# A change to a kernel

A Trainium2 kernel in Tile. Each change is traced through the code before it is run; then its result is given, and at the end why.

## The reference

~~~python
import jax, jax.numpy as jnp
from jax import lax
import numpy as np
D_MODEL = 2048
BATCH = 1
SEQ = 512
DEPTH = 1
DEC_BATCH = 8
DEC_SEQ = 8
PAST_LEN = 4096
PAGE_SIZE = 128
HEAD_DIM = 128
C_A = D_MODEL // 2
C_B = D_MODEL - C_A
H_A = C_A // HEAD_DIM
H_B = C_B // HEAD_DIM
CONV_A = 31
CHUNK = 128
FFN_CONV = 3
D_FF = ((8 * D_MODEL // 3 + 255) // 256) * 256
D_PLE = 256
EPS = 1e-6
kernel_name = "hybrid_conformer_gmlp_decoder_step"
def rmsnorm(x, g):
    x32 = x.astype(jnp.float32)
    y = x32 * lax.rsqrt(jnp.mean(x32 * x32, axis=-1, keepdims=True) + EPS)
    return (y * g.astype(jnp.float32)).astype(x.dtype)
def head_layernorm(x, n_heads, g, b):
    shp = x.shape
    xh = x.astype(jnp.float32).reshape(shp[:-1] + (n_heads, shp[-1] // n_heads))
    mu = jnp.mean(xh, axis=-1, keepdims=True)
    xc = xh - mu
    var = jnp.mean(xc * xc, axis=-1, keepdims=True)
    y = (xc * lax.rsqrt(var + EPS)).reshape(shp)
    return (y * g.astype(jnp.float32) + b.astype(jnp.float32)).astype(x.dtype)
def causal_dwconv(x_ext, w, bias):
    c = x_ext.shape[-1]
    out = lax.conv_general_dilated(
        x_ext, w[:, None, :].astype(x_ext.dtype), window_strides=(1,), padding='VALID',
        dimension_numbers=('NWC', 'WIO', 'NWC'), feature_group_count=c)
    return out + bias.astype(out.dtype)
def chunk_spatial_gate(u, v, w_s, b_s):
    bsz, t, c = v.shape
    lc = min(t, CHUNK)
    n = -(-t // lc)
    pad = n * lc - t
    vp = jnp.pad(v, ((0, 0), (0, pad), (0, 0))).reshape(bsz, n, lc, H_B, HEAD_DIM)
    mask = jnp.tril(jnp.ones((lc, lc), dtype=bool))
    w = jnp.where(mask, w_s[:, :lc, :lc], 0).astype(v.dtype)
    mixed = jnp.einsum('hts,bnshd->bnthd', w, vp)
    mixed = mixed + b_s[:, :lc].T.astype(v.dtype)[None, None, :, :, None]
    mixed = mixed.reshape(bsz, n * lc, c)[:, :t]
    return u * mixed
def layer(x, p, conv_hist, ffn_hist, g_mix, w_in, w_dw_a, b_dw_a, g_ln_a, b_ln_a,
          g_ln_v, b_ln_v, w_s, b_s, w_out, g_ffn, w_up, w_dw_f, b_dw_f, w_down,
          g_ple, w_ple_gate, w_ple_proj):
    t = x.shape[1]
    h = rmsnorm(x, g_mix)
    z = h @ w_in
    a_val = z[..., :C_A]
    a_gate = z[..., C_A:2 * C_A]
    u = z[..., 2 * C_A:2 * C_A + C_B]
    v = z[..., 2 * C_A + C_B:]
    a = a_val * jax.nn.sigmoid(a_gate)
    a_ext = jnp.concatenate([conv_hist.astype(a.dtype), a], axis=1)
    a_out = jax.nn.silu(head_layernorm(causal_dwconv(a_ext, w_dw_a, b_dw_a), H_A, g_ln_a, b_ln_a))
    new_conv_hist = a_ext[:, -(CONV_A - 1):]
    u = jax.nn.gelu(u)
    v_n = head_layernorm(jax.nn.gelu(v), H_B, g_ln_v, b_ln_v)
    b_out = chunk_spatial_gate(u, v_n, w_s, b_s)
    last_start = ((t - 1) // CHUNK) * CHUNK
    chunk_v = v_n[:, last_start:]
    x = x + jnp.concatenate([a_out, b_out], axis=-1) @ w_out
    up = rmsnorm(x, g_ffn) @ w_up
    up_ext = jnp.concatenate([ffn_hist.astype(up.dtype), up], axis=1)
    upc = causal_dwconv(up_ext, w_dw_f, b_dw_f)
    x = x + (jax.nn.silu(upc[..., :D_FF]) * upc[..., D_FF:]) @ w_down
    new_ffn_hist = up_ext[:, -(FFN_CONV - 1):]
    gate = jax.nn.sigmoid(rmsnorm(x, g_ple) @ w_ple_gate)
    x = x + gate * (p @ w_ple_proj)
    return x, new_conv_hist, new_ffn_hist, chunk_v
def setup_inputs(seed: int = 0) -> dict:
    key = jax.random.key(seed)
    ks = jax.random.split(key, 32)
    f32 = jnp.float32
    nrm = lambda k, shp, s: jax.random.normal(k, shp, f32) * s
    return {
        "x_prompt": nrm(ks[0], (BATCH, SEQ, D_MODEL), 1.0),
        "x_sample": nrm(ks[1], (DEC_BATCH, DEC_SEQ, D_MODEL), 1.0),
        "p_prompt": nrm(ks[2], (DEPTH, BATCH, SEQ, D_PLE), 1.0),
        "p_sample": nrm(ks[3], (DEPTH, DEC_BATCH, DEC_SEQ, D_PLE), 1.0),
        "state_conv_a": nrm(ks[4], (DEPTH, DEC_BATCH, CONV_A - 1, C_A), 0.5),
        "state_ffn_conv": nrm(ks[5], (DEPTH, DEC_BATCH, FFN_CONV - 1, 2 * D_FF), 1.0),
        "g_mix": 1.0 + nrm(ks[6], (DEPTH, D_MODEL), 0.1),
        "w_in": nrm(ks[7], (DEPTH, D_MODEL, 2 * C_A + 2 * C_B), D_MODEL ** -0.5),
        "w_dw_a": nrm(ks[8], (DEPTH, CONV_A, C_A), CONV_A ** -0.5),
        "b_dw_a": nrm(ks[9], (DEPTH, C_A), 0.02),
        "g_ln_a": 1.0 + nrm(ks[10], (DEPTH, C_A), 0.1),
        "b_ln_a": nrm(ks[11], (DEPTH, C_A), 0.02),
        "g_ln_v": 1.0 + nrm(ks[12], (DEPTH, C_B), 0.1),
        "b_ln_v": nrm(ks[13], (DEPTH, C_B), 0.02),
        "w_s": nrm(ks[14], (DEPTH, H_B, CHUNK, CHUNK), CHUNK ** -0.5),
        "b_s": nrm(ks[15], (DEPTH, H_B, CHUNK), 0.02),
        "w_out": nrm(ks[16], (DEPTH, C_A + C_B, D_MODEL), (C_A + C_B) ** -0.5),
        "g_ffn": 1.0 + nrm(ks[17], (DEPTH, D_MODEL), 0.1),
        "w_up": nrm(ks[18], (DEPTH, D_MODEL, 2 * D_FF), D_MODEL ** -0.5),
        "w_dw_f": nrm(ks[19], (DEPTH, FFN_CONV, 2 * D_FF), FFN_CONV ** -0.5),
        "b_dw_f": nrm(ks[20], (DEPTH, 2 * D_FF), 0.02),
        "w_down": nrm(ks[21], (DEPTH, D_FF, D_MODEL), D_FF ** -0.5),
        "g_ple": 1.0 + nrm(ks[22], (DEPTH, D_MODEL), 0.1),
        "w_ple_gate": nrm(ks[23], (DEPTH, D_MODEL, D_MODEL), D_MODEL ** -0.5),
        "w_ple_proj": nrm(ks[24], (DEPTH, D_PLE, D_MODEL), D_PLE ** -0.5),
        "g_final": 1.0 + nrm(ks[25], (D_MODEL,), 0.1),
    }
def reference(x_prompt, x_sample, p_prompt, p_sample, state_conv_a, state_ffn_conv,
              g_mix, w_in, w_dw_a, b_dw_a, g_ln_a, b_ln_a, g_ln_v, b_ln_v, w_s, b_s,
              w_out, g_ffn, w_up, w_dw_f, b_dw_f, w_down, g_ple, w_ple_gate, w_ple_proj,
              g_final):
    xp, xs = x_prompt, x_sample
    conv_p, conv_s, ffn_p, ffn_s, cv_p, cv_s = [], [], [], [], [], []
    for i in range(DEPTH):
        params = (g_mix[i], w_in[i], w_dw_a[i], b_dw_a[i], g_ln_a[i], b_ln_a[i],
                  g_ln_v[i], b_ln_v[i], w_s[i], b_s[i], w_out[i], g_ffn[i], w_up[i],
                  w_dw_f[i], b_dw_f[i], w_down[i], g_ple[i], w_ple_gate[i], w_ple_proj[i])
        hist_a0 = jnp.zeros((xp.shape[0], CONV_A - 1, C_A), xp.dtype)
        hist_f0 = jnp.zeros((xp.shape[0], FFN_CONV - 1, 2 * D_FF), xp.dtype)
        xp, ca, cf, cv = layer(xp, p_prompt[i], hist_a0, hist_f0, *params)
        conv_p.append(ca); ffn_p.append(cf); cv_p.append(cv)
        xs, ca, cf, cv = layer(xs, p_sample[i], state_conv_a[i], state_ffn_conv[i], *params)
        conv_s.append(ca); ffn_s.append(cf); cv_s.append(cv)
    y_prompt = rmsnorm(xp, g_final)
    y_sample = rmsnorm(xs, g_final)
    return (y_prompt, y_sample, jnp.stack(conv_p), jnp.stack(conv_s), jnp.stack(ffn_p),
            jnp.stack(ffn_s), jnp.stack(cv_p), jnp.stack(cv_s))
_drawn_inputs = setup_inputs
def setup_inputs(seed=0):
    import zlib
    import numpy as np
    out = dict(_drawn_inputs(seed))
    spreads = {}
    factors = {'b_dw_a': 3.487,
     'b_ln_a': 6.928,
     'b_ln_v': 2.774,
     'b_s': 5.907,
     'b_dw_f': 4.402,
     'g_ple': 3.654}
    for name, (base, spread) in spreads.items():
        noise = np.random.default_rng([zlib.crc32(name.encode()), seed]).standard_normal(out[name].shape)
        drawn = base * np.exp(spread * noise) if base else spread * noise
        out[name] = __import__('jax').numpy.asarray(drawn.astype(out[name].dtype))
    for name, factor in factors.items():
        out[name] = (out[name] * factor).astype(out[name].dtype)
    return out
~~~

## The kernel

This version passes the check below. Parts that the changes do not touch are left out, as marked.

~~~python
from collections import deque
from contextlib import ExitStack
import concourse.bass as bass
import concourse.tile as tile
from concourse import mybir
from concourse._compat import with_exitstack
F32 = mybir.dt.float32
F32R = mybir.dt.float32r
AF = mybir.ActivationFunctionType
ALU = mybir.AluOpType
PSUM = bass.MemoryType.PSUM
P = 128
D = 2048
KT = D // P
SEQ = 512
DB, DS = 8, 8
HT = 288
TOK = 2 * HT
NA = 8
NB = 8
TAPS = 31
HIST = TAPS - 1
DFF = 5632
NF = DFF // P
DPLE = 256
# ... lines 26 to 33 stand in the diff
        (True, ORDER[30:38]), (False, ORDER[38:])]
RATE_D = [1.6, 0.33, 0.33, 0.33, 0.33, 1.6]
RATE_E = 0.6
PAUSE = [1.5, 4.0, 2.0, 2.0, 2.0, 2.0]
HGRP = 6
PRODS = [1, 6, 5, 7, 2, 4, 3]
# ... lines 40 to 46 left out
UNIT = 8
SUB = 4
def plan():
    groups = []
    def add(phase, w, outs, ks):
        groups.append((phase, [(w, m) for m in outs], list(ks)))
    ks = range(KT)
    def gate(i):
        return NA + i
    def val(i):
        return i
    def vee(j):
        return 3 * NA + j
    def you(j):
        return 2 * NA + j
# ... lines 62 to 78 stand in the diff
    for m in range(KT):
        add("proj", "w_ple_proj", [m], range(DPLE // P))
    for j in range(NF):
        add("up", "w_up", [j, NF + j], ks)
    for c, (summed, js) in enumerate(DOWN):
        if summed:
# ... lines 85 to 95 left out
def weight_order():
    tiles, pieces = [], []
    for phase, outs, ks in plan():
        n = len(tiles)
        if phase in ("up", "gate"):
            (w, a), (_, b) = outs
# ... lines 102 to 107 stand in the diff
                tiles += [(w, k, m + 2 * pair + row) for pair in range(2) for k in ks[odd::2]]
            pieces += [(n // UNIT, prod, half) for prod in PRODS for half in range(2)]
        else:
            tiles += [(w, k, m) for k in ks for w, m in outs]
            for s in range(-(-n // SUB), -(-len(tiles) // SUB)):
                pieces.append((s * SUB // UNIT, s % 2))
# ... lines 114 to 116 left out
def trunk_kernel(ctx: ExitStack, tc: tile.TileContext, A, O):
    nc = tc.nc
    groups = plan()
    order, pieces = weight_order()
    n_w = len(order)
    pool = ctx.enter_context(tc.tile_pool(name="sb", bufs=1))
    psum = ctx.enter_context(tc.tile_pool(name="ps", bufs=1, space=PSUM))
    dram = ctx.enter_context(tc.tile_pool(name="dram", bufs=1, space=bass.MemoryType.DRAM))
    def tl(shape, tag, name, bufs=1, dt=F32):
        return pool.tile(shape, dt, tag=tag, name=name, bufs=bufs)
# ... lines 127 to 134 stand in the diff
    HOMES = deque(x for n in (2, 3, 4, 0, 1, 5, 6) for x in by_kind[n])
    STAGE = [HOMES.pop() for _ in range(6)]
    LAST_W, LAST_Y, B12 = [], [], []
    def load_unit(u):
        if u in raws or u * UNIT >= n_w:
            return
        t = tl([P, UNIT * P], "raw", f"raw{u}", bufs=5)
        if u == 0:
            tc.keep_in_program_order(nc.sync.dma_start(t[:, : SUB * P], A["wstream"][u][:, : SUB * P]))
            tc.keep_in_program_order(nc.sync.dma_start(t[:, SUB * P :], A["wstream"][u][:, SUB * P :]))
        elif u < 5:
            tc.keep_in_program_order(nc.sync.dma_start(t, A["wstream"][u]))
        else:
            nc.sync.dma_start(t, A["wstream"][u])
        raws[u] = t
# ... lines 150 to 153 left out
    def six(u, s, half, x, y, add):
        sums["x", half] = tl([P, SUB * P], *x)
        add(sums["x", half], quarter(u, 1, half), quarter(u, 2, half))
        summed_w[s] = sums["y", half] = tl([P, SUB * P], *y)
        add(summed_w[s], sums["x", half], quarter(u, 0, half))
    def add_up(s):
        if s in added or s >= len(pieces) or len(pieces[s]) == 2:
# ... lines 161 to 166 stand in the diff
        add = lambda out, a, b: nc.vector.tensor_tensor(out=out, in0=a, in1=b, op=ALU.add)
        if s in late_sums:
            with tc.issue_after(latest["l"]):
                six(u, s, half, x, y, add)
        elif prod == 6:
            six(u, s, half, x, y, add)
        if prod == 5:
            summed_w[s] = sums["x", half]
        if prod == 7:
            summed_w[s] = quarter(u, 1, half)
            add(summed_w[s], summed_w[s], quarter(u, 0, half))
        if prod == 4:
# ... lines 179 to 184 stand in the diff
        if phase == "gate" or phase == "up" and outs[0][1] < 3:
# ... lines 186 to 196 stand in the diff
            for a in range(4):
                load_unit(p[0] + a)
            src = raws[p[0]][:, p[1] * SUB * P : (p[1] + 1) * SUB * P]
        elif s in summed_w:
            src = summed_w[s]
        else:
            src = quarter(p[0], {1: 0, 2: 3, 4: 2}[p[1]], p[2])
# ... lines 204 to 219 left out
    at = {"tile": 0}
    def weights(i=None):
        n = at["tile"] if i is None else at["tile"] + i
        s = n // SUB
        for a in range(s, s + (4 if s >= 3 else 2)):
            prepare(a)
        if i is None:
            at["tile"] += 1
        h, l = parts[s]
        o = n % SUB * P
        return h[:, o : o + P], l[:, o : o + P]
    vec = tl([P, NVEC - KT], "vec", "vec")
    vec0 = tl([P, KT], "vec0", "vec0")
    nc.scalar.dma_start(vec0, A["vecs"][:, :KT])
    def v(name, i):
        if name == "g_mix":
            return vec0[:, i : i + 1]
        c = VEC[name] + i - KT
        return vec[:, c : c + 1]
    xh, xl = {}, {}
    def split_in(k, src, scale, tags=None):
        tags = tags or (f"xh{k}", f"xl{k}")
        h = tl([P, 2, HT], tags[0], f"xh{k}", dt=F32R)
        l = tl([P, 2, HT], tags[1], f"xl{k}", dt=F32R)
        if scale is None:
            nc.scalar.activation(h, src, AF.Copy)
            nc.vector.tensor_tensor(out=l, in0=src, in1=h.bitcast(F32), op=ALU.subtract)
        else:
            nc.scalar.activation(h, src, AF.Copy, scale=scale)
# ... lines 249 to 254 stand in the diff
            ss["t"] = tl([P, 2, HT], "ssq", "ssq")
            tc.keep_in_program_order(nc.scalar.activation(ss["t"], src, AF.Square))
        else:
            q = tl([P, 2, HT], tag, "sq") if tag else tmp("sq")
            tc.keep_in_program_order(nc.scalar.activation(q, src, AF.Square))
            nc.vector.tensor_tensor(out=ss["t"], in0=ss["t"], in1=q, op=ALU.add)
    def misc(shape, name):
        return psum.tile(shape, F32, tag="misc", name=name, bufs=2)
    def rms():
        r = tl([P, 2, HT], "r", "r")
        for h in range(2):
            ps = misc([P, HT], "rps")
# ... lines 267 to 273 left out
    x0, seen = {}, dram.tile([8, 16], F32, tag="seen", name="seen")
# ... lines 275 to 279 left out
    for what in flow:
        n = int(what[-1] if what[-2:-1] not in "1" else what[-2:])
        if what.startswith("after"):
            src = x0[n][:1, 0, :16] if what[-2] == "x" else raws[n][:1, UNIT * P - 16 :]
# ... lines 284 to 294 left out
    for _ in range(8):
# ... lines 296 to 299 left out
    nc.gpsimd.memset(ones_h, 1.0 / P)
    ones_r = tl([P, P], "ones_r", "ones_r", dt=F32R)
    nc.scalar.activation(ones_r, ones_h, AF.Copy)
    cen = tl([P, P], "cen", "cen")
    nc.gpsimd.memset(cen, -1.0 / P)
    nc.gpsimd.affine_select(out=cen, in_=cen, pattern=[[-1, P]], compare_op=ALU.not_equal,
# ... lines 306 to 336 stand in the diff
        f()
        state["credit"] -= cost
    def deal():
        state["credit"] += state["rate"]
        if chain:
            take(chain)
        while (urgent or todo) and state["credit"] > 0:
            take(urgent or todo)
        if not (urgent or todo):
            state["credit"] = min(state["credit"], 0.0)
    def settle(done):
        while not done():
            take(urgent or chain or todo)
        state["credit"] = max(state["credit"], 0.0)
    def halves(ap):
# ... lines 352 to 358 stand in the diff
        g = tmp(f"ag{i}")
        nc.vector.tensor_tensor(out=g, in0=z, in1=r["t"], op=ALU.mult)
        nc.scalar.activation(g, g, AF.Sigmoid)
        nc.vector.tensor_tensor(out=g, in0=g, in1=r["t"], op=ALU.mult)
        held["gate", i] = g
    def val_done(i, acc):
# ... lines 365 to 367 left out
        es = tl([P, DB, HIST + DS], "es", f"es{i}", bufs=3)
# ... lines 369 to 372 left out
        else:
            tc.keep_in_program_order(nc.gpsimd.dma_start(es[:, :, :HIST], A["histA"][i]))
        nc.vector.tensor_tensor(out=halves(ep[:, HIST:]), in0=acc[:, :, :256], in1=g[:, :, :256], op=ALU.mult)
        nc.vector.tensor_tensor(out=es[:, :, HIST:].rearrange("p (a b) c -> p a b c", a=2),
                                in0=seqs(acc[:, :, 256:HT]), in1=seqs(g[:, :, 256:HT]), op=ALU.mult)
        nc.gpsimd.dma_start(O["conv_a_prompt"][i], ep[:, SEQ:])
        nc.gpsimd.dma_start(O["conv_a_sample"][i], es[:, :, DS:])
# ... lines 380 to 403 stand in the diff
            h, l = scratch(0, "lnh", F32R), scratch(1, "lnl", F32R)
            nc.scalar.activation(h, src, AF.Copy)
            nc.vector.tensor_tensor(out=l, in0=src, in1=h.bitcast(F32), op=ALU.subtract)
            box["parts"] = (h, l)
        def summed(w, h, name):
            ps = misc([P, HT], name)
# ... lines 410 to 419 left out
        def spread():
            box["s"] = box["c"]
            for h in range(2):
                nc.scalar.activation(box["s"][:, h, :], summed(ones_r, h, "var"), AF.Sqrt, bias=eps_t)
        def norm(h):
            x, f = box["cc"][:, h, :], box["s"][:, h, :]
# ... lines 426 to 443 stand in the diff
        box = {}
        def norm():
            ps = misc([P, 4, P], "vps")
            pq = misc([DB * DS, P], "vpq")
            for c in range(4):
                nc.tensor.matmul(ps[:, c, :], gv[:, c * P : (c + 1) * P], cen, start=True, stop=True)
            nc.tensor.matmul(pq, gv[:, SEQ:], cen, start=True, stop=True)
            s = tl([P, 8], "vs", f"vs{j}", bufs=2)
            junk = tl([P, HT], "q", "junk", bufs=2)
            for c in range(4):
                nc.scalar.activation(junk[:, :P], ps[:, c, :], AF.Square, accum_out=s[:, c : c + 1])
            nc.scalar.activation(junk[: DB * DS, :P], pq, AF.Square, accum_out=s[: DB * DS, 4:5])
            for a in (s[:, :4], s[: DB * DS, 4:5]):
                nc.scalar.activation(a, a, AF.Sqrt, bias=eps_t[: a.shape[0]], scale=1.0 / P)
                nc.vector.reciprocal(a, a)
            vn = tl([P, 5, P], "vn", f"vn{j}", bufs=2)
            for c in range(4):
                nc.vector.scalar_tensor_tensor(out=vn[:, c, :], in0=ps[:, c, :], scalar=s[:, c : c + 1],
                                               in1=row("g_ln_v", j), op0=ALU.mult, op1=ALU.mult)
            vs = vn[: DB * DS, 4, :]
            nc.vector.scalar_tensor_tensor(out=vs, in0=pq, scalar=s[: DB * DS, 4:5],
                                           in1=row("g_ln_v", j)[: DB * DS], op0=ALU.mult, op1=ALU.mult)
            nc.vector.tensor_tensor(out=vn[:, :4, :], in0=vn[:, :4, :],
                                    in1=row("b_ln_v", j).unsqueeze(1).to_broadcast([P, 4, P]), op=ALU.add)
            nc.vector.tensor_tensor(out=vs, in0=vs, in1=row("b_ln_v", j)[: DB * DS], op=ALU.add)
            nc.gpsimd.dma_start(O["chunk_v_prompt"][:, j * P : (j + 1) * P], vn[:, 3, :])
            nc.gpsimd.dma_start(O["chunk_v_sample"][:, j * P : (j + 1) * P], vs)
            box["vn"] = vn
        held["vee", j] = (box, norm)
# ... lines 473 to 479 stand in the diff
            vn = box["vn"]
# ... lines 481 to 488 stand in the diff
                                    in0=ps.rearrange("p (a b) c -> p a b c", a=2),
# ... lines 490 to 499 stand in the diff
    x1_d = [dram.tile([P, 2, HT], F32, tag=f"x1d{m}", name=f"x1d{m}") for m in range(KT)]
    proj_d = [dram.tile([P, 2, HT], F32, tag=f"pjd{m}", name=f"pjd{m}") for m in range(KT)]
    hid_d = [dram.tile([P, 2, HT], F32, tag=f"hid{j}", name=f"hidd{j}") for j in range(NF)]
    up_d = {m: dram.tile([P, 2, HT], F32, tag=f"upd{m}", name=f"upd{m}") for j in LATER for m in (j, NF + j)}
    sums_x = []
# ... lines 505 to 512 left out
    def sum_steps(source, tags, name, into):
        box = {}
        def add_in():
            e, o = source()
            ta, tb = tmp(f"ta{name}"), tmp(f"tb{name}")
            nc.vector.tensor_tensor(out=ta[:, 0, :], in0=e[:, 0, :], in1=e[:, 1, :], op=ALU.subtract)
            nc.vector.tensor_tensor(out=ta[:, 1, :], in0=o[:, 1, :], in1=ta[:, 0, :], op=ALU.add)
            nc.vector.tensor_tensor(out=tb[:, 0, :], in0=e[:, 1, :], in1=o[:, 1, :], op=ALU.subtract)
            nc.vector.tensor_tensor(out=tb[:, 1, :], in0=o[:, 0, :], in1=ta[:, 1, :], op=ALU.subtract)
            box.update(e=e, o=o, ta=ta, tb=tb)
# ... lines 523 to 554 left out
    def conv_f(j, m, z):
        box = {}
        def scaled():
# ... lines 558 to 561 left out
            es = e[:, :80].rearrange("p (a b c) -> p a b c", a=2, c=10)
# ... lines 563 to 579 left out
    def hidden(j, done):
        def both():
# ... lines 582 to 612 left out
        hid[j] = (h, l)
# ... lines 614 to 626 left out
    def fetch_two(c, j):
        box = []
        def load():
            first = c == 1 and j[0] == DOWN[c][1][0]
# ... lines 631 to 634 left out
    def fetch_hidden(j):
        box = []
# ... lines 637 to 641 left out
    def sub(out, x, y):
        nc.vector.tensor_tensor(out=out, in0=x, in1=y, op=ALU.subtract)
    later = {}
    def down_four(c, ms):
        ones, sixes, fives = (psum.tile([P, 2, 512], F32, tag="acc", name=f"acc{c}_{ms[0]}_{n}", bufs=3)
                              for n in range(3))
        place = {1: ones, 2: ones, 6: sixes, 7: sixes, 4: sixes, 5: fives, 3: fives}
        o11, o12, o21, o22, first, u = (tl([P, 2, HT], STAGE[n], f"o{c}_{ms[0]}_{n}") for n in range(6))
# ... lines 650 to 652 left out
        for prod in PRODS:
            on = prod not in (1, 6, 5)
# ... lines 655 to 659 left out
            for pair in range(2):
                dst = place[prod][:, pair, :HT]
                for k, two in enumerate(sums_h[c]):
                    wh, wl = weights()
                    bh, bl = two[prod]
                    end = k == len(sums_h[c]) - 1
# ... lines 666 to 688 left out
    def seven(sums, a, b, name, ahead):
        ones, sixes, fives = (banks[n][:, 0, :HT] for n in range(3))
        place = {1: ones, 2: ones, 6: sixes, 7: sixes, 4: sixes, 5: fives, 3: fives}
        first = tl([P, HT], "q", f"uf{name}", bufs=2)
        u = tl([P, HT], "q", f"uu{name}", bufs=2)
        for prod in PRODS:
            ahead(prod)
            for k in range(KT // 2):
# ... lines 697 to 699 left out
                bh, bl = sums[k][prod]
                on = prod not in (1, 6, 5)
# ... lines 702 to 754 left out
    def gate_add(q):
        e, o = box_g[q]["e"], box_g[q]["o"]
        ta, tb = tmp(f"tag{q}"), tmp(f"tbg{q}")
# ... lines 758 to 781 left out
        nc.scalar.activation(g, x, AF.Copy, scale=v("g_ple", m))
# ... lines 783 to 855 left out
    ple = {}
    state["rate"] = RATE1
    last_of, first_of = {}, {}
    for gi, (phase, outs, ks) in enumerate(groups):
        last_of[phase] = gi
        first_of.setdefault(phase, gi)
    n_down = f"down{len(DOWN) - 1}"
    for gi, (phase, outs, ks) in enumerate(groups):
        w0 = outs[0][0]
        final = gi == last_of[phase]
        if phase == "out" and prev == "mix":
# ... lines 867 to 873 stand in the diff
            for k in ks:
                split_in(k, mix[k], None)
            r.clear()
            for k in range(DPLE // P):
                pt = tmp(f"p{k}")
                nc.sync.dma_start(pt, A["pT"][k])
# ... lines 880 to 890 left out
                banks[n] = psum.tile([P, 2, 512], F32, tag="acc", name=f"acc_up{n}", bufs=3)
# ... lines 892 to 911 left out
        if phase == "gate" and prev != "gate":
            freed = homes.pop(len(DOWN) - 1)
            todo.extend(gate_begin(freed))
            LAST_Y.extend(freed + SPARE)
            state["credit"], state["rate"] = 0.0, 1.3
            for n in range(3):
                banks[n] = psum.tile([P, 2, 512], F32, tag="acc", name=f"acc_gate{n}", bufs=3)
        elif phase == "gate":
# ... lines 920 to 925 stand in the diff
        if phase == "tail":
            break
        if phase == "up":
            j = outs[0][1]
            if j == 0:
                todo.extend([(0.0, lambda: load_x1(0)), (0.0, lambda: load_x1(1))])
                for m in range(KT):
                    todo.append((0.0, lambda m=m: load_x1(m + 2)))
                    todo.append((0.7, lambda m=m: add_square(x1s.pop(m), m == 0)))
                todo.append((0.0, lambda: r.update(t=rms())))
            up_pair(j)
            continue
# ... lines 938 to 943 stand in the diff
        accs = [psum.tile([P, 2, 512], F32, tag="acc", name=f"acc{gi}_{n}", bufs=3) for n in range(len(outs))]
        xr = {}
        if phase == "out":
            for _, m in outs:
                xr[m] = tmp(f"xr{m}")
                nc.sync.dma_start(xr[m], A["xT"][m])
# ... lines 950 to 985 stand in the diff
            add_square(x0[KT - 2], False)
            add_square(x0[KT - 1], False)
# ... lines 988 to 993 stand in the diff
                if m < NA:
                    val_done(m, acc)
                elif m < 2 * NA:
                    gated(m - NA, acc[:, :, :HT] if first_gate is None or n else first_gate)
                elif m < 3 * NA:
# ... lines 999 to 1024 left out
    def split_12(k):
        t = tl([P, 2, HT], B12.pop(0), f"x12_{k}", dt=F32R)
        src, scale = x12_in.pop(k), v("g_ple", k)
# ... lines 1028 to 1036 left out
    todo.extend((0.5, lambda k=k: split_12(k)) for k in evens)
    accs = {m: psum.tile([P, 2, 512], F32, tag="acc", name=f"acc_{m}", bufs=3) for m in LAST}
    idle = psum.tile([P, 2, 512], F32, tag="acc", name="idle2", bufs=3)
    pj, gates, squares = {}, {}, {}
    def gate_half(m, h, then=None):
        acc = accs[m]
        for k in range(KT):
            wh, wl = weights(LAST.index(m) * KT + k)
            bh, bl = halves_of(k, h)
# ... lines 1046 to 1074 left out
    def finish_half(h):
        ps = misc([P, HT], "rps")
        nc.tensor.matmul(ps, ones_d, ss["t"][:, h, :], start=True, stop=False)
        for m in LAST:
# ... lines 1079 to 1082 left out
            one = nc.tensor.matmul(ps, ones_d, squares[m][:, h, :], start=False, stop=m == LAST[-1]).ins
# ... lines 1084 to 1123 left out
def kernel(**inputs):
# ... lines 1125 to 1152 left out
    A = {k: nc.dram_tensor(f"in_{k}", a.shape, F32, kind="ExternalInput").ap() for k, a in arrays.items()}
# ... lines 1154 to 1170 left out
~~~

## The check

Each version is built for the chip and then run in the instruction-level simulator with its race detector on. The run must end, and the outputs must be finite and agree with the reference within bounds. A version can fail by a data race, a semaphore race, a deadlock, NaN or inf, wrong values, a read of memory that it has not written, or a refusal by the build. The simulator fills memory that was never written with NaN and refuses most reads of bytes that still belong to an earlier tile. Tile gives a tile its slot at its first write; tiles of one tag take their slots in the order in which the code first writes them, while other ready work may be reordered; a deadlock over slots is found when the kernel is built.

## Change 1, to the kernel above

~~~diff
--- before.py
+++ after.py
@@ -26,8 +26,12 @@
 EPS = 1e-6
 EXT = DB * (2 + DS) + 2 + SEQ
 RATE1, RATE2, RATE3 = 1.65, 1.7, 1.0
+RATE_BOTH = 0.15, 1.4
 LAST = [14, 15]
 LATE = [5, 6, 7]
+EARLY = [k for k in (0, 1, 2, 3, 8, 9, 10, 11, 12, 13, 4, 5, 6, 7, 14, 15) if k not in LATE]
+SUMMED = range(8)
+MIXED = [1, 6, 2, 5, 7, "A0", 4, "A1", "B0", 3, "B1"]
 LATER = [0, 1, NF - 1]
 ORDER = [j for j in range(NF) if j not in LATER] + LATER
 DOWN = [(False, ORDER[:6]), (True, ORDER[6:14]), (True, ORDER[14:22]), (True, ORDER[22:30]),
@@ -62,17 +66,14 @@
     add("mix", "w_in", [gate(0), val(0), gate(1)], ks)
     add("mix", "w_in", [val(1)], ks)
     for i in range(2, NA):
-        add("mix", "w_in", [vee(i - 2)], ks)
-        add("mix", "w_in", [you(i - 2)], ks)
         add("mix", "w_in", [gate(i)], ks)
         add("mix", "w_in", [val(i)], ks)
-    add("mix", "w_in", [vee(NB - 2)], ks)
-    add("mix", "w_in", [you(NB - 2)], ks)
+        add("both", "w_in", [vee(i - 2), you(i - 2)], ks)
+    add("both", "w_in", [vee(NB - 2), you(NB - 2)], ks)
     add("mix", "w_in", [vee(NB - 1), you(NB - 1)], ks)
-    early = [k for k in range(KT) if k not in LATE]
-    add("out", "w_out", [0, 1, 2], early)
+    add("out", "w_out", [0, 1, 2], EARLY)
     for m in range(3, KT):
-        add("out", "w_out", [m], early)
+        add("out", "w_out", [m], EARLY)
     add("out2", "w_out", [0, 1, 2], LATE)
     for m in range(3, KT):
         add("out2", "w_out", [m], LATE)
@@ -102,6 +103,14 @@
             for m, odd in ((a, 0), (b, 0), (b, 1), (a, 1)):
                 tiles += [(w, k, m) for k in range(odd, KT, 2)]
             pieces += [(n // UNIT, prod, half) for prod in PRODS for half in range(2)]
+        elif phase == "both":
+            (w, a), (_, b) = outs
+            for m, odd in ((a, 0), (b, 0), (b, 1), (a, 1)):
+                tiles += [(w, k, m) for k in SUMMED[odd::2]]
+            for m in (a, b):
+                tiles += [(w, k, m) for k in ks if k not in SUMMED]
+            pieces += [(n // UNIT + 2 + "AB".index(x[0]), int(x[1])) if isinstance(x, str)
+                       else (n // UNIT, x, None) for x in MIXED]
         elif phase.startswith("quad"):
             w, m = outs[0]
             for row, odd in ((0, 0), (1, 0), (1, 1), (0, 1)):
@@ -127,8 +136,7 @@
     def tmp(name, shape=(P, 2, HT)):
         return tl(list(shape), "t", name, bufs=6)
     raws, parts = {}, {}
-    early = [k for k in range(KT) if k not in LATE]
-    TAGS = ([f"{n}{k}" for k in early for n in ("xh", "xl")] + [f"hd{n}" for n in range(12)]
+    TAGS = ([f"{n}{k}" for k in EARLY for n in ("xh", "xl")] + [f"hd{n}" for n in range(12)]
             + [f"res{k}" for k in range(KT - 2)] + [f"{n}{k}" for k in LATE[:2] for n in ("xh", "xl")])
     SPARE = [f"xh{LATE[2]}", f"xl{LATE[2]}", f"res{KT - 2}", f"res{KT - 1}"]
     by_kind = {n: [TAGS[7 * q + n] for q in range(KT // 2)] for n in range(7)}
@@ -161,6 +169,8 @@
             return
         added.add(s)
         u, prod, half = pieces[s]
+        if half is None:
+            return add_in_place(s, u, prod)
         for a in range(NEEDS[prod] + 2):
             load_unit(u + a)
         x, y = (SPARE[half], f"sx{u}_{half}"), (SPARE[2 + half], f"sy{u}_{half}")
@@ -179,6 +189,22 @@
             add(sums["y", half], sums["y", half], quarter(u, 3, half))
         if prod == 3:
             summed_w[s] = sums["y", half]
+    def slot(u, n):
+        return raws[u + n // 2][:, n % 2 * SUB * P : (n % 2 + 1) * SUB * P]
+    def add_in_place(s, u, prod):
+        for a in range(4):
+            load_unit(u + a)
+        q = [slot(u, n) for n in range(4)]
+        def put(n, a, b, op=ALU.add):
+            nc.vector.tensor_tensor(out=q[n], in0=q[a], in1=q[b], op=op)
+        if prod == 6:
+            put(1, 1, 2)
+            put(0, 1, 0)
+        if prod == 7:
+            put(1, 0, 2, ALU.subtract)
+        if prod == 3:
+            put(0, 0, 3)
+        summed_w[s] = q[{1: 0, 6: 0, 2: 3, 5: 1, 7: 1, 4: 2, 3: 0}[prod]]
     summed_w, added, latest = {}, set(), {}
     units, late_units = 0, set()
     for phase, outs, ks in groups:
@@ -186,11 +212,12 @@
             late_units.add(units // UNIT)
         units += len(outs) * len(ks)
     late_sums = {s for s, p in enumerate(pieces) if len(p) == 3 and p[1] == 6 and p[0] in late_units}
+    own_time = {s for s, p in enumerate(pieces) if len(p) == 3 and p[2] is None and p[1] in (6, 7)}
     def prepare(s):
         if s in parts or s >= len(pieces):
             return
         for a in range(s, s + 3):
-            if a == s or a not in late_sums:
+            if a == s or a not in late_sums and a not in own_time:
                 add_up(a)
         p = pieces[s]
         if len(p) == 2:
@@ -249,6 +276,22 @@
             nc.vector.scalar_tensor_tensor(out=l, in0=src, scalar=scale, in1=h.bitcast(F32),
                                            op0=ALU.mult, op1=ALU.subtract)
         xh[k], xl[k] = h, l
+    def split_quarters(k, src, scale):
+        quarters = []
+        for h, tag in enumerate((f"xh{k}", f"xl{k}")):
+            t = tl([P, 2, HT], tag, f"xq{k}_{h}", dt=F32R)
+            nc.scalar.activation(t[:, 0, :], src[:, h, :], AF.Copy, scale=scale)
+            nc.vector.scalar_tensor_tensor(out=t[:, 1, :], in0=src[:, h, :], scalar=scale,
+                                           in1=t[:, 0, :].bitcast(F32), op0=ALU.mult, op1=ALU.subtract)
+            quarters.append(t)
+        xq[k] = quarters
+    xq = {}
+    def first_split(k):
+        (split_quarters if k in SUMMED[::2] else split_in)(k, x0[k], v("g_mix", k))
+    def of_half(k, h):
+        if k in xq:
+            return xq[k][h][:, 0, :], xq[k][h][:, 1, :]
+        return xh[k][:, h, :], xl[k][:, h, :]
     ss = {}
     def add_square(src, first, tag=None):
         if first:
@@ -306,31 +349,28 @@
                             fill=1.0 - 1.0 / P, base=0, channel_multiplier=1)
     cen_r = tl([P, P], "cen_r", "cen_r", dt=F32R)
     nc.scalar.activation(cen_r, cen, AF.Copy)
-    wsT, rows = [], {}
+    rows, wsb = {}, tl([DB * DS, NB, DB * DS], "hd2", "wsb")
     def load_mixing():
-        for q in range(2):
-            t = tl([P, 4, P], f"hd{q}", f"wsT{q}")
-            nc.sync.dma_start(t, A["wsT"][:, 4 * q : 4 * q + 4, :])
-            nc.gpsimd.affine_select(out=t, in_=t, pattern=[[0, 4], [1, P]], compare_op=ALU.is_ge,
-                                    fill=0.0, base=0, channel_multiplier=-1)
-            wsT.append(t)
-        wsb = tl([DB * DS, NB, DB * DS], "hd2", "wsb")
         nc.gpsimd.memset(wsb, 0.0)
         for b in range(DB):
             nc.sync.dma_start(wsb[b * DS : (b + 1) * DS, :, b * DS : (b + 1) * DS], A["wsT"][0:DS, :, 0:DS])
         nc.gpsimd.affine_select(out=wsb, in_=wsb, pattern=[[0, NB], [1, DB * DS]], compare_op=ALU.is_ge,
                                 fill=0.0, base=0, channel_multiplier=-1)
-        wsT.append(wsb)
-        for n, (name, tag) in enumerate((("b_s", 3), ("g_ln_v", 5), ("b_ln_v", 7))):
-            rows[name] = []
-            for q in range(2):
-                t = tl([P, 4, P], f"hd{tag + q}", f"{name}{q}")
-                nc.sync.dma_start(t, A[name][4 * q : 4 * q + 4, :].rearrange("(o h) c -> o h c", o=1)
-                                    .to_broadcast([P, 4, P]))
-                rows[name].append(t)
+        for j in range(2):
+            load_rows(j)
+    ROWS = {"b_s": 1, "g_ln_v": 2, "b_ln_v": 3}
+    def load_rows(j):
+        if j >= NB:
+            return
+        t = rows[j] = tl([P, 4, P], f"hd{3 + j % 2}", f"rows{j}")
+        nc.gpsimd.dma_start(t[:, 0, :], A["wsT"][:, j, :])
+        for name, n in ROWS.items():
+            nc.gpsimd.dma_start(t[:, n, :], A[name][j : j + 1, :].to_broadcast([P, P]))
+        nc.gpsimd.affine_select(out=t[:, 0, :], in_=t[:, 0, :], pattern=[[1, P]], compare_op=ALU.is_ge,
+                                fill=0.0, base=0, channel_multiplier=-1)
     def row(name, h):
-        return rows[name][h // 4][:, h % 4, :]
-    todo, chain, urgent = deque(), deque(), deque()
+        return rows[h][:, ROWS[name], :]
+    todo, chain, urgent, waiting = deque(), deque(), deque(), deque()
     state = {"credit": 0.0, "rate": 0.0}
     def take(queue):
         cost, f = queue.popleft()
@@ -352,7 +392,8 @@
         return ap.rearrange("p (a b) -> p a b", a=2)
     def seqs(ap):
         return ap.rearrange("p a (b c) -> p a b c", c=DS)
-    res, mix = {}, {}
+    res, mix, mixes = {}, {}, {}
+    mix_d = [dram.tile([P, 2, HT], F32, tag=f"mixd{k}", name=f"mixd{k}") for k in range(KT)]
     held = {}
     r = {}
     def gated(i, z):
@@ -380,24 +421,40 @@
         conv_a(i, ep, es)
     def conv_a(i, ep, es):
         box = {}
+        def sample(k):
+            n = k if k < 9 else (k - 1) % 8 + 1
+            if n == 0 or k > 8 and n == 1:
+                box["old"] = box.get("new")
+                box["new"] = tl([P, 9, DB * DS], ("ssq", "pa")[len(box["slots"]) % 2], f"smp{i}_{k}")
+                box["slots"].append(box["new"])
+                if k:
+                    add_samples(box["old"], 9, box["new"][:, 0, :].rearrange("p (a b) -> p a b", a=2))
+            out = box["new"][:, n, :].rearrange("p (b c) -> p b c", c=DS)
+            w, x = v("w_dw_a", i * TAPS + k), es[:, :, k : k + DS]
+            if k == 0:
+                nc.scalar.activation(out, x, AF.Identity, bias=v("b_dw_a", i), scale=w)
+            else:
+                nc.scalar.activation(out, x, AF.Copy, scale=w)
+            if k == TAPS - 1:
+                add_samples(box["new"], n + 1, box["c"][:, :, 256:HT])
+        def add_samples(t, n, out):
+            nc.vector.tensor_reduce(out=out, in_=t[:, :n, :].rearrange("p k (a b) -> p a b k", a=2),
+                                    op=ALU.add, axis=mybir.AxisListType.X)
+        box["slots"] = []
         def tap(k):
             w = v("w_dw_a", i * TAPS + k)
             if k == 0:
                 box["c"] = tl([P, 2, HT], "cv", f"cv{i}", bufs=2)
-                cp, cs = box["c"][:, :, :256], box["c"][:, :, 256:HT]
+                cp = box["c"][:, :, :256]
                 b = v("b_dw_a", i)
                 tc.keep_in_program_order(nc.vector.tensor_scalar(
                     out=cp, in0=halves(ep[:, :SEQ]), scalar1=w, scalar2=b, op0=ALU.mult, op1=ALU.add))
-                tc.keep_in_program_order(nc.vector.tensor_scalar(
-                    out=seqs(cs), in0=es[:, :, :DS].rearrange("p (a b) c -> p a b c", a=2),
-                    scalar1=w, scalar2=b, op0=ALU.mult, op1=ALU.add))
+                sample(k)
                 return
-            cp, cs = box["c"][:, :, :256], box["c"][:, :, 256:HT]
+            cp = box["c"][:, :, :256]
             tc.keep_in_program_order(nc.vector.scalar_tensor_tensor(
                 out=cp, in0=halves(ep[:, k : k + SEQ]), scalar=w, in1=cp, op0=ALU.mult, op1=ALU.add))
-            tc.keep_in_program_order(nc.vector.scalar_tensor_tensor(
-                out=seqs(cs), in0=es[:, :, k : k + DS].rearrange("p (a b) c -> p a b c", a=2),
-                scalar=w, in1=seqs(cs), op0=ALU.mult, op1=ALU.add))
+            sample(k)
         def scratch(n, name, dt=F32):
             return tl([P, 2, HT], f"hd{5 + n}" if i > LATE[0] else f"res{LATE[n]}", f"{name}{i}", dt=dt)
         def parts_of(src):
@@ -426,18 +483,28 @@
             nc.vector.reciprocal(f, f)
             nc.vector.tensor_tensor(out=x, in0=x, in1=f, op=ALU.mult)
         def fin():
-            m = tl([P, 2, HT], f"hd{LATE.index(i)}" if i in LATE else f"res{i}", f"mix{i}")
+            m = tl([P, 2, HT], f"hd{LATE.index(i)}", f"mix{i}") if i in LATE else box["cc"]
             nc.scalar.activation(m, box["cc"], AF.Silu, bias=v("b_ln_a", i), scale=v("g_ln_a", i))
+            if i not in LATE:
+                nc.gpsimd.dma_start(mix_d[i], m)
             mix[i] = m
         for k in range(TAPS):
             todo.append((0.74, lambda k=k: tap(k)))
         def begin():
+            if i > LATE[0] and not state.get("plain"):
+                waiting.append(begin)
+                return
             chain.extend([(0.7, lambda: parts_of(box["c"])), (0.0, centre), (0.7, square), (0.0, spread),
                           (2.2, lambda: norm(0)), (2.2, lambda: norm(1)), (0.0, fin)])
         todo.append((0.0, begin))
+    def times_r(g, acc):
+        if callable(acc):
+            acc(g)
+        else:
+            nc.vector.tensor_tensor(out=g, in0=acc[:, :, :HT], in1=r["t"], op=ALU.mult)
     def vee_done(j, acc):
         g = tmp(f"gv{j}")
-        nc.vector.tensor_tensor(out=g, in0=acc[:, :, :HT], in1=r["t"], op=ALU.mult)
+        times_r(g, acc)
         gv = tmp(f"gw{j}", (P, TOK))
         nc.scalar.activation(halves(gv[:, :SEQ]), g[:, :, :256], AF.Gelu_apprx_tanh)
         nc.scalar.activation(halves(gv[:, SEQ:]), g[:, :, 256:], AF.Gelu_apprx_tanh)
@@ -473,7 +540,7 @@
         urgent.append((2.5, norm))
     def you_done(j, acc):
         g = tmp(f"gu{j}")
-        nc.vector.tensor_tensor(out=g, in0=acc[:, :, :HT], in1=r["t"], op=ALU.mult)
+        times_r(g, acc)
         nc.scalar.activation(g, g, AF.Gelu_apprx_tanh)
         box, _ = held.pop(("vee", j))
         def mixing():
@@ -481,8 +548,8 @@
             ps = misc([P, 4, P], "mps")
             pq = misc([P, DB * DS], "mpq")
             for c in range(4):
-                nc.tensor.matmul(ps[:, c, :], vn[:, c, :], wsT[j // 4][:, j % 4, :], start=True, stop=True)
-            nc.tensor.matmul(pq, vn[: DB * DS, 4, :], wsT[2][:, j, :], start=True, stop=True)
+                nc.tensor.matmul(ps[:, c, :], vn[:, c, :], rows[j][:, 0, :], start=True, stop=True)
+            nc.tensor.matmul(pq, vn[: DB * DS, 4, :], wsb[:, j, :], start=True, stop=True)
             t = tmp(f"tm{j}")
             b = row("b_s", j)
             nc.vector.tensor_tensor(out=t[:, :, :256].rearrange("p a (b c) -> p a b c", c=P),
@@ -490,10 +557,99 @@
                                     in1=b.unsqueeze(1).unsqueeze(1).to_broadcast([P, 2, 2, P]), op=ALU.add)
             nc.vector.tensor_tensor(out=seqs(t[:, :, 256:HT]), in0=pq.rearrange("p (a b c) -> p a b c", a=2, c=DS),
                                     in1=b[:, :DS].unsqueeze(1).unsqueeze(1).to_broadcast([P, 2, 4, DS]), op=ALU.add)
-            m = tl([P, 2, HT], f"res{NA + j}", f"mix{NA + j}")
-            nc.vector.tensor_tensor(out=m, in0=t, in1=g, op=ALU.mult)
-            mix[NA + j] = m
+            nc.vector.tensor_tensor(out=t, in0=t, in1=g, op=ALU.mult)
+            if j < NB - 1:
+                nc.gpsimd.dma_start(mix_d[NA + j], t)
+            else:
+                mixes[NA + j] = t
+            mix[NA + j] = t
+            load_rows(j + 2)
         urgent.append((2.1, mixing))
+    MSUMS = ["hd1", "hd5", "hd6", "hd7", "hd8", "res0", "res1", "res2", "res3", "res8", "res9", "res10",
+             "res11", "res12", "res13", "res4"]
+    MKEPT = ["res14", "res15"]
+    MFREE = deque(["hd8", "res4", "res8", "res9", "res10", "res11", "res12", "res13", "res14", "res15", "res3",
+                   "res2", "res1"])
+    sums_m = {}
+    def load_mix(k):
+        mixes[k] = tl([P, 2, HT], MFREE.popleft(), f"mixin{k}")
+        nc.gpsimd.dma_start(mixes[k], mix_d[k])
+    def mix_sums(q):
+        box = {}
+        def add_in():
+            e, o = (tmp(f"xm{2 * q + n}") for n in range(2))
+            for n, g in enumerate((e, o)):
+                nc.scalar.activation(g, x0[2 * q + n], AF.Copy, scale=v("g_mix", 2 * q + n))
+            ta, tb = tmp(f"tam{q}"), tmp(f"tbm{q}")
+            nc.vector.tensor_tensor(out=ta[:, 0, :], in0=e[:, 0, :], in1=e[:, 1, :], op=ALU.subtract)
+            nc.vector.tensor_tensor(out=ta[:, 1, :], in0=o[:, 1, :], in1=ta[:, 0, :], op=ALU.add)
+            nc.vector.tensor_tensor(out=tb[:, 0, :], in0=e[:, 1, :], in1=o[:, 1, :], op=ALU.subtract)
+            nc.vector.tensor_tensor(out=tb[:, 1, :], in0=o[:, 0, :], in1=ta[:, 1, :], op=ALU.subtract)
+            box.update(a=ta, b=tb)
+        def parts_in(name, n):
+            h, l = (tl([P, 2, HT], MSUMS[4 * q + n + a], f"sm{q}_{n + a}", dt=F32R) for a in range(2))
+            nc.scalar.activation(h, box[name], AF.Copy)
+            nc.vector.tensor_tensor(out=l, in0=box[name], in1=h.bitcast(F32), op=ALU.subtract)
+            one, two = (5, 6) if name == "a" else (7, 4)
+            sums_m[one, q] = h[:, 0, :], l[:, 0, :]
+            sums_m[two, q] = h[:, 1, :], l[:, 1, :]
+        return [(1.8, add_in), (0.7, lambda: parts_in("a", 0)), (0.7, lambda: parts_in("b", 2))]
+    def quarter_of(prod, q):
+        if prod in (1, 2, 3):
+            return of_half(2 * q + (prod > 1), int(prod == 3))
+        return sums_m[prod, q]
+    def pair_by_both(a, b):
+        settle(lambda: len(sums_m) == 4 * len(SUMMED) // 2)
+        X, Y = (psum.tile([P, 2, 512], F32, tag="acc", name=f"acc_{m}", bufs=3) for m in (a, b))
+        kept = [tl([P, 2, HT], tag, f"kept{a}_{n}") for n, tag in enumerate(MKEPT)]
+        first, u, five, z = (t[:, h, :] for t in kept for h in range(2))
+        place = {1: (X, 0), 2: (X, 0), 5: (X, 1), 3: (X, 1), 6: (Y, 0), 7: (Y, 0), 4: (Y, 0)}
+        plain = [k for k in range(KT) if k not in SUMMED]
+        def sub(out, x, y):
+            nc.vector.tensor_tensor(out=out, in0=x, in1=y, op=ALU.subtract)
+        def done_a(g):
+            nc.vector.tensor_tensor(out=g[:, 0, :], in0=X[:, 0, :HT], in1=r["t"][:, 0, :], op=ALU.mult)
+            sub(g[:, 1, :], X[:, 1, :HT], u)
+            nc.vector.tensor_tensor(out=g[:, 1, :], in0=g[:, 1, :], in1=r["t"][:, 1, :], op=ALU.mult)
+        def done_b(g):
+            sub(g[:, 0, :], Y[:, 0, :HT], first)
+            nc.vector.tensor_tensor(out=g[:, 1, :], in0=Y[:, 1, :HT], in1=z, op=ALU.add)
+            nc.vector.tensor_tensor(out=g, in0=g, in1=r["t"], op=ALU.mult)
+        for what in MIXED:
+            if isinstance(what, str):
+                t, half = (X, Y)["AB".index(what[0])], int(what[1])
+                for k in plain[half * SUB : (half + 1) * SUB]:
+                    wh, wl = weights()
+                    for w, part in ((wh, 0), (wh, 1), (wl, 0)):
+                        for h in range(2):
+                            fresh = t is Y and h == 1 and k == plain[0] and w is wh and part == 0
+                            nc.tensor.matmul(t[:, h, :HT], w, of_half(k, h)[part], start=fresh,
+                                             stop=k == plain[-1] and w is wl, skip_group_check=True)
+                state["rate"] = RATE_BOTH[1]
+            else:
+                t, h = place[what]
+                on = what not in (1, 5, 6)
+                for q in range(len(SUMMED) // 2):
+                    wh, wl = weights()
+                    xa, xb = quarter_of(what, q)
+                    end = q == len(SUMMED) // 2 - 1
+                    nc.tensor.matmul(t[:, h, :HT], wh, xa, start=q == 0 and not on, stop=False, skip_group_check=on)
+                    nc.tensor.matmul(t[:, h, :HT], wh, xb, start=False, stop=False, skip_group_check=on)
+                    nc.tensor.matmul(t[:, h, :HT], wl, xa, start=False, stop=end, skip_group_check=on)
+                state["rate"] = RATE_BOTH[0]
+            deal()
+            if what == 1:
+                nc.scalar.activation(first, X[:, 0, :HT], AF.Copy)
+            if what == 6:
+                sub(u, Y[:, 0, :HT], first)
+            if what == 5:
+                nc.scalar.activation(five, X[:, 1, :HT], AF.Copy)
+            if what == 7:
+                sub(z, Y[:, 0, :HT], first)
+                sub(z, z, five)
+            if what == 3:
+                vee_done(a - 3 * NA, done_a)
+        you_done(b - 2 * NA, done_b)
     hid = {}
     up = {}
     rows_f = {}
@@ -867,7 +1023,10 @@
             settle(lambda: not urgent and all(k in mix for k in ks))
             for k in ks:
                 if k not in split_now:
-                    split_in(k, mix[k], None)
+                    if k not in mixes:
+                        load_mix(k)
+                    xq.pop(k, None)
+                    split_in(k, mixes[k], None)
         if phase == "out2" and prev == "out":
             settle(lambda: not (urgent or chain or todo))
             state["credit"], state["rate"] = 0.0, 1.75
@@ -920,6 +1079,13 @@
             state["rate"] = 0.45
         if phase == "mix":
             state["rate"] = RATE3 if final else RATE1
+            if final:
+                state["plain"] = True
+                while waiting:
+                    todo.appendleft((0.0, waiting.pop()))
+                for k in EARLY:
+                    if k in mix:
+                        load_mix(k)
         if phase == "out":
             state["rate"] = RATE3 if len(outs) == 3 else RATE2
         prev = phase
@@ -938,6 +1104,9 @@
         if phase == "gate":
             gate_pair(outs[0][1])
             continue
+        if phase == "both":
+            pair_by_both(outs[0][1], outs[1][1])
+            continue
         if phase.startswith("quad"):
             down_four(int(phase[4:]), [m for _, m in outs])
             continue
@@ -950,36 +1119,37 @@
         split_now = set()
         if gi == 0:
             prepare(0)
-            split_in(0, x0[0], v("g_mix", 0))
-            split_in(1, x0[1], v("g_mix", 1))
+            first_split(0)
+            first_split(1)
         for ki, k in enumerate(ks):
             if gi == 0 and k == 10:
                 load_mixing()
             if w0 == "w_down":
                 settle(lambda k=k: k in hid)
-                bh, bl = hid[k]
+                b = [(hid[k][0][:, h, :], hid[k][1][:, h, :]) for h in range(2)]
             elif w0 == "w_ple_proj":
-                bh, bl = ple[k]
+                b = [(ple[k][0][:, h, :], ple[k][1][:, h, :]) for h in range(2)]
             else:
-                bh, bl = xh[k], xl[k]
+                b = [of_half(k, h) for h in range(2)]
             for n, (w, m) in enumerate(outs):
                 wh, wl = weights()
                 st, sp = ki == 0, ki == len(ks) - 1
                 for h in range(2):
-                    nc.tensor.matmul(accs[n][:, h, :HT], wh, bh[:, h, :], start=st, stop=False)
+                    nc.tensor.matmul(accs[n][:, h, :HT], wh, b[h][0], start=st, stop=False)
                 for h in range(2):
-                    nc.tensor.matmul(accs[n][:, h, :HT], wh, bl[:, h, :], start=False, stop=False)
+                    nc.tensor.matmul(accs[n][:, h, :HT], wh, b[h][1], start=False, stop=False)
                 for h in range(2):
-                    nc.tensor.matmul(accs[n][:, h, :HT], wl, bh[:, h, :], start=False, stop=sp)
+                    nc.tensor.matmul(accs[n][:, h, :HT], wl, b[h][0], start=False, stop=sp)
                 if at["tile"] % SUB == 0:
                     deal()
             if gi == 0:
                 if k + 2 < KT:
-                    split_in(k + 2, x0[k + 2], v("g_mix", k + 2))
+                    first_split(k + 2)
                 if k >= 2:
                     add_square(x0[k - 2], k == 2)
-            if final and phase == "mix" and k in mix and k not in LATE:
-                split_in(k, mix[k], None)
+            if final and phase == "mix" and k in mixes and k not in LATE:
+                xq.pop(k, None)
+                split_in(k, mixes[k], None)
                 split_now.add(k)
         first_gate = None
         if gi == 0:
@@ -988,6 +1158,8 @@
             first_gate = tmp("ag_raw")
             nc.scalar.activation(first_gate, accs[0][:, :, :HT], AF.Copy)
             r["t"] = rms()
+            for q in range(len(SUMMED) // 2):
+                urgent.extend(mix_sums(q))
         for n, (w, m) in enumerate(outs):
             acc = accs[n]
             if w == "w_in":
~~~

### Trace

1. Hunks in order.
 - Constants: `EARLY`, `SUMMED = range(8)`, `MIXED`, `RATE_BOTH`.
 - `plan`: the vee/you pairs 0 to 6 become phase "both"; "out" walks `EARLY`, "out2" walks `LATE = [5, 6, 7]`.
 - `weight_order`: 32 tiles and 11 pieces per "both" group.
 - `add_in_place`: vector sums inside the `raw` tiles (5 slots); `own_time` delays products 6 and 7.
 - `split_quarters`, `xq`, `of_half`: the even summed k hold per-half tiles in tags `xh{k}`/`xl{k}`.
 - `load_rows`: tags hd3/hd4; `wsb` in hd2.
 - conv_a: sample taps go through ScalarE into tags ssq/pa, then `tensor_reduce`; `fin` spills to `mix_d`; `waiting` holds back conv 6 and 7.
 - `you_done`: spills the product. `load_mix`, `mix_sums`, `pair_by_both` are new, with tags hd1, hd5-8, res* and the acc banks.
 - Main loop: calls `of_half`, adds `xq.pop` in two places.

2. Tile count of "both". Quarters give 4+4+4+4 = 16 tiles (units u, u+1); the remaining k, 8..15, give 8 for a (unit u+2) and 8 for b (u+3). Pieces: 7 products plus 4 plain = 11, times 4 = 44 `weights()` calls. `pair_by_both` makes 7*4 + 4*4 = 44. Equal.

3. Do in-place sums destroy a quarter too early? Let q0..q3 be a-even, b-even, b-odd, a-odd. Piece 0 (product 1) copies q0 into parts. Piece 1 (6) does q1=q1+q2, q0=q1+q0, only at its own `prepare` because of `own_time`. Piece 2 reads q3, piece 3 (5) reads q1. Piece 4 (7) does q1=q0-q2, also in its own time, after piece 3. Product 3 (index 9) is added up earliest at `prepare(7)`, after indices 1 and 4 have read q0. Nothing is lost.

4. Algebra, with D11=xe0, D12=xe1, D21=xo0, D22=xo1. The data factors are 5: D11-D12; 6: D22+D11-D12; 7: D12-D22; 4: D21-D22-D11+D12. Product 6 weights are q0+q1+q2, product 3 weights q0+q1+q2+q3.
 `u = P6-P1`; a half 1 = P5+P3-u. The q0 coefficient is -(D22+D11-D12)+D11+D22 = D12. q3: D22. q1: (D11-D12)+D22-(D22+D11-D12) = 0. Right.
 b half 0 = P6+P7+P4-P1. q0: (D22+D11-D12)+(D12-D22)-D11 = 0. q1 (product 7 weight is q0+q1): D22+D11-D12+D12-D22 = D11. q2: D22+D11-D12+D21-D22-D11+D12 = D21. Right.
 b half 1 adds `z = P6+P7-P1-P5`: q1 gives D11-(D11-D12) = D12, q2 gives D22. Right.

5. PSUM flags. `X[:, 0]`, `X[:, 1]`, `Y[:, 0]`, `Y[:, 1]` are 2 KiB each, one bank apiece. Starts: product 1 in X0, 6 in Y0, 5 in X1, and `fresh` in Y1 at k=8. The Trainium skill says a first-flagged matmul clears only its own bank over the written quadrants, so no group clears another. `first`, `five`, `u`, `z` are taken before A0, 4 or B0 add to their banks. Sound.

6. Raw slots: piece A0 asks for unit u+5 while u is still to be read by product 3. That DMA is not kept in program order and the readers of u need units up to u+3 at most, so it can wait without a cycle.

7. Sum slots. q=0 writes hd1, hd5-7; q=1 reads x0[2], x0[3] and writes hd8, res0-2; q=2 writes res3, res8-10; q=3 writes res11-13, res4. The x0 tags stand in left-out lines; if they are res{k}, each is read before its slot is reused. `urgent` is drained before `todo`, so conv 0's scratch in res5/res6 is coded after the sums.

8. Could `fin` of conv 7 claim hd2 before `mixing` of j=7 reads `wsb` there? `begin` for 6 and 7 is held until `plain`. The final mix group has 8 deals, one chain item each; two chains are 14 items, and the following settle takes `urgent` first. `mixing` is coded earlier.

9. Rows: `load_rows(j + 2)` follows the last read of `rows[j]` inside `mixing`, and `urgent` is FIFO, so norm of j+2 finds its row. `affine_select` keeps t-s >= 0, the lower-triangular mask transposed. Fine.

10. Sample taps: k=0..8 fill 9 columns of the first tile; k=9 carries its sum into column 0 and writes column 1; k=17 and k=25 do likewise. k=30 gives n = 29%8+1 = 6, and sums 7 columns. All were written.

11. Does every user of `of_half` see the right tile after x is replaced by mix? `split_quarters` runs for `SUMMED[::2]` = 0, 2, 4, 6, so `xq` holds keys 0, 2, 4, 6. `of_half` tests `if k in xq` first. The removals are `xq.pop(k, None)` in the final mix loop, guarded by `k not in LATE`, and in the "out" entry loop over `ks = EARLY`. `EARLY` excludes 5, 6, 7. Keys 0, 2 and 4 go; key 6 does not.

12. Following key 6 into "out2". The entry code there is still `for k in ks: split_in(k, mix[k], None)` and `r.clear()`, with no pop. It sets `xh[6]`, `xl[6]`. The loop then builds `b = [of_half(k, h) for h in range(2)]`; for k=6 this returns `xq[6][h]`, the split of x*g_mix block 6. `xq` is a new name, so no left-out line can clear it.

13. How does this appear? The old xq6 tiles gain readers throughout "out2", and a tile's release depends on all accessors. The new xh6 tile, first written by `split_in(6)`, therefore waits until those matmuls end. They do not need it, since nobody reads `xh[6]`; the split is not pinned in program order and other work can pass. No cycle is visible. Bytes read are written, still owned and finite. Blocks 5 and 7 are not in `xq` and are right.

14. Size: w_out rows 768..895 multiply normalised-weight x instead of the SiLU output of head 6. One of 16 contraction blocks is replaced by unrelated data of order 1, an error of about a quarter (sqrt(128/2048)) in every element of x before the FFN. That is far beyond rounding.

15. Ranking: the stale key 6 in `xq` is certain on every schedule. A deadlock through the delayed xh6 slot, which also holds hd1, is the lesser possibility. The forecast is finite but wrong values in y_prompt, y_sample and the ffn histories.

Verdict before the run: it gives wrong values (chance of passing: 4 in 100).

### Result

The version gave wrong values.

~~~text
output 0 (1, 512, 2048): relative error 2.709e-01 (under 2e-2 is asked for); farthest at (0, 273, 984): -0.312686026096344 for -2.467700242996216
output 1 (8, 8, 2048): relative error 2.808e-01 (under 2e-2 is asked for); farthest at (1, 3, 290): 1.5401370525360107 for -0.07810873538255692
output 2 (1, 1, 30, 1024): relative error 3.173e-06 (under 2e-2 is asked for); farthest at (0, 0, 4, 930): -3.3585879802703857 for -3.358609437942505
output 3 (1, 8, 30, 1024): relative error 1.508e-06 (under 2e-2 is asked for); farthest at (0, 2, 24, 173): -2.788938283920288 for -2.788959264755249
output 4 (1, 1, 2, 11264): relative error 2.639e-01 (under 2e-2 is asked for); farthest at (0, 0, 1, 10339): 1.8750824928283691 for 0.7199996113777161
output 5 (1, 8, 2, 11264): relative error 2.692e-01 (under 2e-2 is asked for); farthest at (0, 4, 0, 7285): 0.014877388253808022 for -1.5893183946609497
output 6 (1, 1, 128, 1024): relative error 1.356e-06 (under 2e-2 is asked for); farthest at (0, 0, 31, 292): 4.755595684051514 for 4.755626201629639
output 7 (1, 8, 8, 1024): relative error 1.444e-06 (under 2e-2 is asked for); farthest at (0, 5, 4, 461): 4.419959545135498 for 4.4199934005737305
~~~

## Trying a fix

Steps 11 and 12 found it: key 6 stays in `xq`, so "out2" multiplies by the stale block. Outputs 0, 1, 4 and 5, at 0.264 to 0.281, lie downstream of that product; outputs 2, 3, 6 and 7, near 1e-6, do not.

~~~diff
--- before.py
+++ after.py
@@ -1032,4 +1032,5 @@
             state["credit"], state["rate"] = 0.0, 1.75
             for k in ks:
+                xq.pop(k, None)
                 split_in(k, mix[k], None)
             r.clear()
~~~

With key 6 gone, `of_half` falls through to the fresh `xh[6]` and `xl[6]`; keys 5 and 7 were never in `xq`. No tile is added. The new tiles wait only for the readers of the old ones, all coded before "out2", since "out" skips block 6. The remaining risk is a smaller error in the spilled mix blocks, hidden under the large one; the errors fit one wrong block of 16, so a pass is likely. Chance of passing: 90 in 100.

The patched version passed the check.

The pass confirms that the stale key 6 was the only fault the check met; the patched version was not run on a chip. The added `xq.pop(k, None)` cures the fault and gives up no part of the change. It still leaves each refresh site to drop its own key. Another place is `split_in`, beside `xh[k], xl[k] = h, l`, where one line would drop the key at every refresh that goes through `split_in`.

## Why change 1 failed

The rule comes from the code: `of_half` prefers `xq[k]` whenever the key is there, so a refresh of `xh[k]` and `xl[k]` that a later lookup is to see has to drop or renew it. A chip would compute the same wrong values, since the operand is chosen while the program is built. Before the change `xq` did not exist, and the loop read `xh[k], xl[k]`.

The trace in hindsight. The forecast of the trace was right, and step 14's estimate of about a quarter fits the reported errors. Steps 11, 12 and 14 decide the case, and they hold. The first run settles the doubt that step 15 left: the build found no slot deadlock and the run ended. That run's accurate outputs 6 and 7 supported the vee half of step 4 but did not separately show the you half. The pass of the patched version supports that half too, through the outputs that follow `w_out`. Step 7 left the x0 tags open, as they stand in left-out lines.

To carry over. When a change adds a second table that a lookup prefers over the old one, list its keys and check that each is removed or renewed wherever the old entry is refreshed for a later lookup, including a late phase whose code the change does not touch.
